# Final FFN block pair and final norm, split into two token halves on all engines, with the output store cut into pieces

A Trainium2 kernel in raw Bass, reviewed for correctness before it was run.

## The reference

~~~python
import math
import jax, jax.numpy as jnp
from jax import lax
import numpy as np
D_MODEL = 1024
BATCH = 1
SEQ = 512
DEPTH = 2
N_MIXERS = 2
N_A = (DEPTH + 1) // 2
N_B = DEPTH // 2
A_HEADS = 16
A_KV_HEADS = 4
A_GROUP = A_HEADS // A_KV_HEADS
A_HEAD_DIM = 64
A_QKV = A_HEADS * A_HEAD_DIM + 2 * A_KV_HEADS * A_HEAD_DIM
WINDOW = 128
BLK = 128
B_HEADS = 16
Q_LORA = 384
KV_LORA = 256
NOPE_DIM = 64
ROPE_DIM = 32
V_DIM = 64
B_IN = Q_LORA + KV_LORA + ROPE_DIM
ROPE_THETA = 10000.0
D_FF = int(math.ceil(8 * D_MODEL / 3 / 256) * 256)
EPS = 1e-6
NEG = -1e30
kernel_name = "hybrid_swa_sink_alibi_mla_swiglu_encoder"
def _rmsnorm(x, g):
    x32 = x.astype(jnp.float32)
    y = x32 * lax.rsqrt(jnp.mean(x32 * x32, axis=-1, keepdims=True) + EPS)
    return (y * g.astype(jnp.float32)).astype(x.dtype)
def _alibi_slopes(n):
    return jnp.asarray(2.0 ** (-8.0 * np.arange(1, n + 1) / n), dtype=jnp.float32)
def _band(t, nb):
    pad = [(0, 0), (BLK, BLK)] + [(0, 0)] * (t.ndim - 2)
    tp = jnp.pad(t, pad).reshape((t.shape[0], nb + 2, BLK) + t.shape[2:])
    return jnp.concatenate([tp[:, :-2], tp[:, 1:-1], tp[:, 2:]], axis=2)
def _windowed_gqa(h, pos, w_qkv, sink, w_o):
    B, S, _ = h.shape
    nb = S // BLK
    qkv = h @ w_qkv
    q, k, v = jnp.split(qkv, [A_HEADS * A_HEAD_DIM, A_HEADS * A_HEAD_DIM + A_KV_HEADS * A_HEAD_DIM], axis=-1)
    q = q.reshape(B, nb, BLK, A_KV_HEADS, A_GROUP, A_HEAD_DIM) * (A_HEAD_DIM ** -0.5)
    kb = _band(k.reshape(B, S, A_KV_HEADS, A_HEAD_DIM), nb)
    vb = _band(v.reshape(B, S, A_KV_HEADS, A_HEAD_DIM), nb)
    qi = jnp.arange(nb)[:, None] * BLK + jnp.arange(BLK)[None, :]
    ki = (jnp.arange(nb)[:, None] - 1) * BLK + jnp.arange(3 * BLK)[None, :]
    mask = (jnp.abs(qi[:, :, None] - ki[:, None, :]) <= WINDOW) & (ki >= 0)[:, None, :] & (ki < S)[:, None, :]
    qpos = pos.reshape(B, nb, BLK)
    kpos = _band(pos, nb)
    dist = jnp.abs(qpos[:, :, :, None] - kpos[:, :, None, :]).astype(jnp.float32)
    slopes = _alibi_slopes(A_HEADS).reshape(A_KV_HEADS, A_GROUP)
    scores = jnp.einsum('bnqkgd,bnskd->bnkgqs', q, kb).astype(jnp.float32)
    scores = scores - slopes[None, None, :, :, None, None] * dist[:, :, None, None]
    scores = jnp.where(mask[None, :, None, None], scores, NEG)
    sink_col = jnp.broadcast_to(sink.astype(jnp.float32).reshape(1, 1, A_KV_HEADS, A_GROUP, 1, 1),
                                scores.shape[:-1] + (1,))
    p = jax.nn.softmax(jnp.concatenate([scores, sink_col], axis=-1), axis=-1)[..., :-1]
    out = jnp.einsum('bnkgqs,bnskd->bnqkgd', p.astype(vb.dtype), vb)
    return out.reshape(B, S, A_HEADS * A_HEAD_DIM) @ w_o
def _rope(t, pos):
    half = ROPE_DIM // 2
    inv_freq = ROPE_THETA ** (-jnp.arange(half, dtype=jnp.float32) * 2.0 / ROPE_DIM)
    ang = pos.astype(jnp.float32)[:, :, None] * inv_freq[None, None, :]
    cos = jnp.cos(ang)[:, :, None, :]
    sin = jnp.sin(ang)[:, :, None, :]
    t32 = t.astype(jnp.float32)
    t1, t2 = t32[..., :half], t32[..., half:]
    return jnp.concatenate([t1 * cos - t2 * sin, t1 * sin + t2 * cos], axis=-1).astype(t.dtype)
def _mla(h, pos, w_in, g_q, g_kv, w_uq, w_ukv, w_o):
    B, S, _ = h.shape
    nb = S // BLK
    lat = h @ w_in
    cq, ckv, k_rope = jnp.split(lat, [Q_LORA, Q_LORA + KV_LORA], axis=-1)
    cq = _rmsnorm(cq, g_q)
    ckv = _rmsnorm(ckv, g_kv)
    q = (cq @ w_uq).reshape(B, S, B_HEADS, NOPE_DIM + ROPE_DIM)
    kv = (ckv @ w_ukv).reshape(B, S, B_HEADS, NOPE_DIM + V_DIM)
    q_nope, q_rope = q[..., :NOPE_DIM], q[..., NOPE_DIM:]
    k_nope, v = kv[..., :NOPE_DIM], kv[..., NOPE_DIM:]
    q_rope = _rope(q_rope, pos)
    k_rope = _rope(k_rope[:, :, None, :], pos)
    k = jnp.concatenate([k_nope, jnp.broadcast_to(k_rope, (B, S, B_HEADS, ROPE_DIM))], axis=-1)
    q = jnp.concatenate([q_nope, q_rope], axis=-1) * ((NOPE_DIM + ROPE_DIM) ** -0.5)
    qb = q.reshape(B, nb, BLK, B_HEADS, NOPE_DIM + ROPE_DIM).transpose(1, 0, 2, 3, 4)
    def attend(qblk):
        s = jnp.einsum('bqhd,bkhd->bhqk', qblk, k).astype(jnp.float32)
        p = jax.nn.softmax(s, axis=-1)
        return jnp.einsum('bhqk,bkhd->bqhd', p.astype(v.dtype), v)
    o = lax.map(attend, qb)
    o = o.transpose(1, 0, 2, 3, 4).reshape(B, S, B_HEADS * V_DIM)
    return o @ w_o
def _swiglu(h, w_gu, w_down):
    g, u = jnp.split(h @ w_gu, 2, axis=-1)
    return (jax.nn.silu(g) * u) @ w_down
def setup_inputs(seed: int = 0) -> dict:
    key = jax.random.key(seed)
    ks = jax.random.split(key, 20)
    def w(k, shape, fan_in):
        return jax.random.normal(k, shape, jnp.float32) * (fan_in ** -0.5)
    def gain(k, shape):
        return 1.0 + 0.02 * jax.random.normal(k, shape, jnp.float32)
    x = jax.random.normal(ks[0], (BATCH, SEQ, D_MODEL), jnp.float32)
    offset = jax.random.randint(ks[1], (BATCH, 1), 0, 1024, dtype=jnp.int32)
    positions = offset + jnp.arange(SEQ, dtype=jnp.int32)[None, :]
    return {
        "x": x,
        "positions": positions,
        "norm_mix": gain(ks[2], (DEPTH, D_MODEL)),
        "norm_ffn": gain(ks[3], (DEPTH, D_MODEL)),
        "a_w_qkv": w(ks[4], (N_A, D_MODEL, A_QKV), D_MODEL),
        "a_sink": 0.5 * jax.random.normal(ks[5], (N_A, A_HEADS), jnp.float32),
        "a_w_o": w(ks[6], (N_A, A_HEADS * A_HEAD_DIM, D_MODEL), A_HEADS * A_HEAD_DIM),
        "b_w_in": w(ks[7], (N_B, D_MODEL, B_IN), D_MODEL),
        "b_g_q": gain(ks[8], (N_B, Q_LORA)),
        "b_g_kv": gain(ks[9], (N_B, KV_LORA)),
        "b_w_uq": w(ks[10], (N_B, Q_LORA, B_HEADS * (NOPE_DIM + ROPE_DIM)), Q_LORA),
        "b_w_ukv": w(ks[11], (N_B, KV_LORA, B_HEADS * (NOPE_DIM + V_DIM)), KV_LORA),
        "b_w_o": w(ks[12], (N_B, B_HEADS * V_DIM, D_MODEL), B_HEADS * V_DIM),
        "ffn_w_gu": w(ks[13], (DEPTH, D_MODEL, 2 * D_FF), D_MODEL),
        "ffn_w_down": w(ks[14], (DEPTH, D_FF, D_MODEL), D_FF),
        "final_norm": gain(ks[15], (D_MODEL,)),
    }
def reference(x, positions, norm_mix, norm_ffn, a_w_qkv, a_sink, a_w_o, b_w_in, b_g_q, b_g_kv,
              b_w_uq, b_w_ukv, b_w_o, ffn_w_gu, ffn_w_down, final_norm):
    h = x
    for i in range(DEPTH):
        j = i // N_MIXERS
        hn = _rmsnorm(h, norm_mix[i])
        if i % N_MIXERS == 0:
            mix = _windowed_gqa(hn, positions, a_w_qkv[j], a_sink[j], a_w_o[j])
        else:
            mix = _mla(hn, positions, b_w_in[j], b_g_q[j], b_g_kv[j], b_w_uq[j], b_w_ukv[j], b_w_o[j])
        h = h + mix.astype(h.dtype)
        h = h + _swiglu(_rmsnorm(h, norm_ffn[i]), ffn_w_gu[i], ffn_w_down[i]).astype(h.dtype)
    return _rmsnorm(h, final_norm)
_drawn_inputs = setup_inputs
def setup_inputs(seed=0):
    import zlib
    import numpy as np
    out = dict(_drawn_inputs(seed))
    spreads = {}
    factors = {'norm_mix': 5.948,
     'norm_ffn': 2.866,
     'a_sink': 5.193,
     'b_g_q': 8.0,
     'b_g_kv': 8.0,
     'final_norm': 2.86}
    for name, (base, spread) in spreads.items():
        noise = np.random.default_rng([zlib.crc32(name.encode()), seed]).standard_normal(out[name].shape)
        drawn = base * np.exp(spread * noise) if base else spread * noise
        out[name] = __import__('jax').numpy.asarray(drawn.astype(out[name].dtype))
    for name, factor in factors.items():
        out[name] = (out[name] * factor).astype(out[name].dtype)
    return out
~~~

## The kernel before

This version passed the check below.

Parts that the change does not touch are left out, as marked.

~~~python
from contextlib import ExitStack
import numpy as np
import concourse.bass as bass
from concourse import mybir
F32 = mybir.dt.float32
F32R = mybir.dt.float32r
I32 = mybir.dt.int32
ALU = mybir.AluOpType
ACT = mybir.ActivationFunctionType
AX_X = mybir.AxisListType.X
P = 128
D = 1024
KD = D // P
T = 512
NT = T // P
HEADS = 16
GROUPS = 4
HG = HEADS // GROUPS
HD = 64
WINDOW = 128
QL, KVL, ROPE, NOPE = 384, 256, 32, 64
B_IN = QL + KVL + ROPE
QK = NOPE + ROPE
DFF = 2816
FB = DFF // P
HALF = FB // 2
EPS = 1e-6
MASKED = -1e36
SLOT = HALF * P
SA = 1 + 3 * P
C_K, C_V, C_Q, C_WOA = 0, 2, 4, 10
C_FFN0 = C_WOA + KD
C_HALF = 2 * HALF + KD
C_LAT = C_FFN0 + 2 * C_HALF
C_B = C_LAT + 4
C_WOB = C_B + 2 * GROUPS
C_FFN1 = C_WOB + KD
C_END = C_FFN1 + 2 * C_HALF
W_COLS = KD * P
W_DOWN = HALF * P
W_LAT = 2 * B_IN
W_UQ = QL // P * HG * QK
W_UKV = KVL // P * HG * 2 * HD
U_K, U_WOA = 0, 2
U_FFN0 = U_WOA + KD
U_B = U_FFN0 + 2 * C_HALF
U_WOB = U_B + 4 * GROUPS
U_FFN1 = U_WOB + KD
T_A = KD
A_KB = [(0, 2), (0, 3), (1, 3), (2, 2)]
A_T0 = [0, 2, 5, 8]
A_TG = 10
A_BLOCKS = GROUPS * NT
A_SCORE_BANKS = (0, 1, 2, 7)
# ... lines 55 to 58 left out
T_BPRE = T_A + A_TG * GROUPS
T_B = T_BPRE + 6
B_T = [[4, 5, 6, 7], [8, 9, 10, 11], [13, 14, 15, 17], [19, 20, 21, 22], [24, 25, 26, 27], [28, 29, 30, 31], [33, 34, 35, 37], [39, 40, 41, 42], [44, 45, 46, 47], [48, 49, 50, 51], [53, 54, 55, 57], [59, 60, 61, 62], [64, 65, 66, 67], [68, 69, 70, 71], [72, 73, 74, 75], [76, 77, 78, 79]]
B_Q = [[0, 1, 2, 3], [12, 16, 18, 23], [32, 36, 38, 43], [52, 56, 58, 63]]
T_FIN = T_B + 5 * HG * GROUPS
B_PROJ_Q = [[0, 1, 2, 3], [8, 9, 10, 11], [14, 16, 18, 19], [22, 24, 26, 27]]
B_PROJ_K = [[4, 6], [12, 13], [20, 21], [28, 29]]
B_PROJ_V = [[5, 7], [15, 17], [23, 25], [30, 31]]
B_FREED = [(1, 1), (1, 2), (1, 3), (1, 4), (0, 1), (0, 2), (0, 3), (0, 4), (1, 5), (1, 6), (1, 7), (1, 8), (0, 5), (0, 6), (1, 9), (0, 7), (1, 10), (0, 8), (1, 11), (1, 12), (0, 9), (0, 10), (1, 13), (0, 11), (1, 14), (0, 12), (1, 15), (1, 16), (0, 13), (0, 14), (0, 15), (0, 16)]
O_NORM0, O_A = 0, 1
O_NORM1 = O_A + 4 * GROUPS
O_B = O_NORM1 + 1
O_NORM3 = O_B + 2 * GROUPS
S_A = 16
S_B = S_A + 16 * GROUPS
INV_FREQ = np.float32(10000.0) ** (-np.arange(16, dtype=np.float32) * np.float32(2.0) / np.float32(32))
ROUND = 12582912.0
SLOPES = [float(np.float32(2.0 ** (-8.0 * (i + 1) / HEADS))) for i in range(HEADS)]
TAB_STEPS = 21
LRS_KV, LRS_Q = 6, 7
# ... lines 79 to 86 left out
def build(nc, x, positions, norm_mix, norm_ffn, a_w_qkv, a_sink, a_w_o, b_w_in, b_g_q, b_g_kv,
          b_w_uq, b_w_ukv, b_w_o, ffn_w_gu, ffn_w_down, final_norm, out):
    ctx = ExitStack()
    with ctx:
# ... lines 91 to 179 left out
        banks = [ctx.enter_context(nc.psum_tensor(f"bank{i}", [P, T], F32)) for i in range(8)]
        lat_banks = [banks[3], banks[4], banks[0], banks[4], banks[3]]
        def sem(name):
            return ctx.enter_context(nc.semaphore(name))
# ... lines 184 to 249 left out
        lat_q_ready = sem("lat_q_ready")
        lat_kv_ready = sem("lat_kv_ready")
        lsq_ready = sem("lsq_ready")
        kv_sq_ready = sem("kv_sq_ready")
        lrms_ready = sem("lrms_ready")
        lrs_step = sem("lrs_step")
        latn_ready = sem("latn_ready")
        rope_v = sem("rope_v")
        krope_hi = sem("krope_hi")
        krope_ready = sem("krope_ready")
        krope_pool = sem("krope_pool")
        silu_ready = sem("silu_ready")
        silu_rs_ready = sem("silu_rs_ready")
        f_hi_ready = sem("f_hi_ready")
        f_ready = sem("f_ready")
        out_ready = [sem("out_ready_v"), sem("out_ready_a")]
        out_sent = sem("out_sent")
        def wait(eng, s, value):
            eng.wait_ge(s, value)
            if not isinstance(value, int):
                eng.nop(nofuse=True)
        def wait_on(eng, s, value):
            eng.wait_ge(s, value)
        def f(ap):
            return ap.bitcast(F32)
        def raw_part(s, cols, kv):
            w = w_raw[s][:, 0:cols]
            return w if not kv else w.rearrange("p (b c d) -> p b c d", c=2, d=HD)
        def split_part(w, s, cols, kv):
            w = w[s][:, 0:cols]
            return w if not kv else w.rearrange("p (c b d) -> p b c d", c=2, d=HD)
        class Norm:
            def __init__(self, number, gain, block_sem, block_base, tiles, sums, o_index):
                self.number, self.gain, self.base = number, gain, KD * number
                self.block_sem, self.block_base = block_sem, block_base
                self.sq, self.ss = tiles
                self.sums, self.o_index = sums, o_index
        K_ORDER = [6, 7, 4, 5, 0, 1, 2, 3]
        K_HALVES = (slice(W_COLS // 2, W_COLS), slice(0, W_COLS // 2))
        later = (sq1, ss1)
        U_DOWN0 = U_FFN0 + C_HALF + 2 * HALF
        U_DOWN1 = U_FFN1 + C_HALF + 2 * HALF
        norms = [
            Norm(0, 0, None, None, (None, None), sums_n[:], O_NORM0),
            Norm(1, 2, proj_free, U_WOA, later, banks[4][:, 0:8], O_NORM1),
            Norm(2, 1, proj_free, U_DOWN0, later, banks[0][:, 0:8], None),
            Norm(3, 3, proj_free, U_WOB, later, banks[4][:, 0:8], O_NORM3),
            Norm(4, None, proj_free, U_DOWN1, later, banks[5][:, 0:8], None)]
        qkv_v = a_w_qkv[0].rearrange("(k p) (j n) -> p k j n", p=P, n=P)
        v_v = a_w_qkv[0].rearrange("(k p) n -> p k n", p=P)
        wo_v = [w[0].rearrange("(k p) (m n) -> p k m n", p=P, n=P) for w in (a_w_o, b_w_o)]
        gu_v = [ffn_w_gu[i].rearrange("(k p) (j n) -> p k j n", p=P, n=P) for i in range(2)]
        down_v = [ffn_w_down[i].rearrange("(k p) (m n) -> p k m n", p=P, n=P) for i in range(2)]
        in_v = b_w_in[0].rearrange("(k p) n -> p k n", p=P)
# ... lines 304 to 307 left out
        def _(sp):
            def load(c2, s, src, cols):
                if not (isinstance(c2, int) and c2 == 0):
                    wait(sp, w_ready, 2 * c2 + s - 1)
                dst = w_raw[s][:, 0:src.shape[1] * cols].rearrange("p (k n) -> p k n", n=cols)
                sp.dma_start(dst, src).then_inc(w_in[s], 16)
            xv = x[0].rearrange("(t p) d -> p t d", p=P)
            for t in range(NT):
                sp.dma_start(x_n[:, t, :], xv[:, t, :]).then_inc(x_in[t], 16)
            def load_gain(i, g, landed):
                with nc.allow_non_contiguous_dma(reason="gains by partition"):
                    sp.dma_start(gains[:, i, :, 0], g.rearrange("(k p) -> p k", p=P)).then_inc(landed, 16)
            load_gain(0, norm_mix[0], gain_in)
            load(0, 0, qkv_v[:, :, 8, :], P)
            load(0, 1, qkv_v[:, :, 9, :], P)
            for i in range(2):
                sp.dma_start(q01_raw[i][:].rearrange("p (k n) -> p k n", n=P), qkv_v[:, :, i, :]).then_inc(q01_in[i], 16)
            sp.dma_start(pos_k[:], positions[0].partition_broadcast(P)).then_inc(near_in, 16)
            with nc.allow_non_contiguous_dma(reason="positions by partition"):
                sp.dma_start(pos_q[:], positions[0].rearrange("(t p) -> p t", p=P)).then_inc(near_in, 16)
            sp.dma_start(sink_in[:], a_sink[0].partition_broadcast(P)).then_inc(near_in, 16)
            for s in range(2):
                load(C_V // 2, s, v_v[:, 4 * s:4 * s + 4, (HEADS + GROUPS) * HD:], GROUPS * HD)
            for i, g in enumerate((norm_mix[1], norm_ffn[0], norm_ffn[1])):
                load_gain(i + 1, g, small_in)
            with nc.allow_non_contiguous_dma(reason="gains by partition"):
                sp.dma_start(g_q[:], b_g_q[0].rearrange("(k p) -> p k", p=P)).then_inc(small_in, 16)
                sp.dma_start(g_kv[:], b_g_kv[0].rearrange("(k p) -> p k", p=P)).then_inc(small_in, 16)
            sp.wait_ge(ks_ready, 2)
            for src, dst in ((ks_hi, kx_hi), (ks_lo, kx_lo)):
                for half in range(2):
                    there, here = slice((1 - half) * HD, (2 - half) * HD), slice(half * HD, (half + 1) * HD)
                    sp.dma_start(f(dst[there, :, :]), f(src[here, :, :])).then_inc(kx_in, 16)
            for g in range(1, GROUPS):
                for s in range(2):
# ... lines 343 to 357 left out
            load_wo(0, C_WOA)
            sp.wait_ge(w_used, C_WOA + 1)
            with nc.allow_non_contiguous_dma(reason="positions by partition"):
                sp.dma_start(pos_r[:], positions[0].rearrange("(t p) -> p t", p=P)).then_inc(pos_in, 16)
            load_ffn(0, C_FFN0)
            for i in range(4):
                load(C_LAT // 2 + i // 2, i % 2, in_v[:, 2 * i:2 * i + 2, :], B_IN)
            with sp.Fori(0, GROUPS) as g:
                load(C_B // 2 + g, 0, uq_v[:, :, g, :], HG * QK)
                load(C_B // 2 + g, 1, ukv_v[:, :, g, :], HG * 2 * HD)
            load_wo(1, C_WOB)
            sp.wait_ge(w_used, C_WOB + 1)
            sp.dma_start(g_fin[:], final_norm.rearrange("(k n) -> k n", n=P).partition_broadcast(P)) \
                .then_inc(gfin_in, 16)
            load_ffn(1, C_FFN1)
            ov = out[0].rearrange("(t p) d -> p t d", p=P)
            for t in range(NT):
                sp.wait_ge(out_ready[t % 2], t // 2 + 1)
                sp.dma_start(ov[:, t, :], out_n[:, t, :]).then_inc(out_sent, 16)
            sp.wait_ge(out_sent, 16 * NT)
        @block.gpsimd
        def _(pool):
            def w_split_hi(c2, s, cols, kv=False):
                wait(pool, w_in[s], 16 * c2 + 16)
                if not (isinstance(c2, int) and c2 == 0):
                    wait(pool, w_used, 2 * c2 + s - 1)
                pool.tensor_scalar(split_part(w_hi, s, cols, kv), raw_part(s, cols, kv), 1.0, 1.0, ALU.mult, ALU.mult) \
                    .then_inc(w_hi_ready, 1)
            def sum_squares(n, m, b, first=False):
                wait(pool, sq_ready, n.base + m + 1)
                if first:
                    if n.number > 1:
                        pool.wait_ge(st_done, n.number - 1)
                    pool.tensor_scalar(n.ss[:], n.sq[:, b, :], 1.0, 1.0, ALU.mult, ALU.mult).then_inc(ss_ready, 1)
                else:
                    wait(pool, ss_ready, n.base + m)
                    pool.tensor_tensor(n.ss[:], n.ss[:], n.sq[:, b, :], ALU.add).then_inc(ss_ready, 1)
            pool.memset(sums_n[:], 1.0).then_inc(ss_ready, KD)
            pool.memset(ident[:], 0.0).then_inc(pool_consts, 1)
            pool.wait_ge(pool_consts, 1)
            pool.affine_select(out=ident[:], in_=ident[:], compare_op=ALU.not_equal, fill=1.0, base=0,
# ... lines 399 to 405 left out
            pool.wait_ge(near_in, 3 * 16)
            pool.wait_ge(rs_n_ready, 1)
            for qb in range(NT):
                k0, nk = A_KB[qb]
                pool.tensor_tensor(dist_i[:, qb, 0:nk * P], pos_k[:, k0 * P:(k0 + nk) * P],
                                   pos_q[:, qb:qb + 1].to_broadcast([P, nk * P]), ALU.subtract).then_inc(near_p, 1)
            for s in range(2):
                w_split_hi(C_V // 2, s, 4 * GROUPS * HD)
# ... lines 414 to 423 left out
            def a_sink_column(b):
                pool.tensor_copy(s_a[:, b % 2, :, 0:1],
                                 minus_sink[:, b // NT * HG:(b // NT + 1) * HG].unsqueeze(2)).then_inc(sinkcol_ready, 1)
            pool.wait_ge(near_p, 3 * NT)
            pool.wait_ge(vec_consts, 2)
# ... lines 429 to 505 left out
            def ffn_half(layer, half, n, next_cols):
                c2 = ((C_FFN0, C_FFN1)[layer] + half * C_HALF) // 2
                j0 = (2 * layer + half) * HALF
                def hidden(j, cols, first=False, second=False):
                    if not second:
                        w_split_hi(c2 + j + 1, 0, cols)
# ... lines 512 to 519 left out
                        w_split_hi(c2 + j + 1, 1, cols)
                hidden(0, W_COLS, first=half == 0)
                hidden(1, W_COLS, second=half == 0)
                with pool.Fori(2, HALF - 1) as j:
                    hidden(j, W_COLS)
                hidden(HALF - 1, W_DOWN)
                def pair(i, cols, first=False):
                    for s in range(2):
                        if cols:
                            w_split_hi(c2 + HALF + 1 + i, s, cols)
                        if n is not None:
                            sum_squares(n, 2 * i + s, s, first=first and s == 0)
                pair(0, W_DOWN, first=True)
                with pool.Fori(1, KD // 2 - 1) as i:
                    pair(i, W_DOWN)
                pair(KD // 2 - 1, next_cols)
            wo_phase(norms[1], C_WOA)
            ffn_half(0, 0, None, W_COLS)
            pool.wait_ge(pos_in, 16)
            for i in range(ROPE // 2):
                pool.memset(inv_f[:, i:i + 1], float(INV_FREQ[i])).then_inc(pool_consts, 1)
            ffn_half(0, 1, norms[2], W_LAT)
            w_split_hi(C_LAT // 2 + 1, 0, W_LAT)
            w_split_hi(C_LAT // 2 + 1, 1, W_LAT)
            w_split_hi(C_B // 2, 0, W_UQ)
            w_split_hi(C_B // 2, 1, W_UKV, kv=True)
            pool.wait_ge(lrs_step, LRS_KV)
            for t in range(NT):
                view = lat[:, t, QL:QL + KVL]
                pool.tensor_scalar(view, view, lat_stat[:, 2, NT + t:NT + t + 1], 1.0, ALU.mult, ALU.mult) \
                    .then_inc(latn_ready, 1)
            pool.wait_ge(pt_free, T_BPRE + 6)
            pool.wait_ge(latn_ready, NT)
            for hd in (2, 3):
# ... lines 554 to 566 left out
            def b_w_hi(g, s):
                cols = W_COLS if g == GROUPS else (W_UQ, W_UKV)[s]
                w_split_hi(C_B // 2 + g, s, cols, kv=cols == W_UKV and g < GROUPS)
            def o_split(pair):
                pool.wait_ge(o_read, 2 * pair + 2)
                pool.tensor_scalar(ot_hi[:, pair, :], o_sum[:], 1.0, 1.0, ALU.mult, ALU.mult).then_inc(o_rounded, 1)
                pool.wait_ge(o_rounded, pair + 1)
                pool.tensor_tensor(ot_lo[:, pair, :], o_sum[:], f(ot_hi[:, pair, :]), ALU.subtract).then_inc(o_free, 1)
            def b_w_rest(g, s):
                c2 = C_B // 2 + g
                cols = W_COLS if g == GROUPS else (W_UQ, W_UKV)[s]
                kv = s == 1 and g < GROUPS
                pool.wait_ge(w_hi_ready, 2 * c2 + s + 1)
                pool.wait_ge(w_ready, 2 * c2 + s)
                pool.tensor_tensor(split_part(w_lo, s, cols, kv), raw_part(s, cols, kv), f(split_part(w_hi, s, cols, kv)),
                                   ALU.subtract).then_inc(w_ready, 1)
            b_w_hi(1, 0)
            normalise(0, 0)
# ... lines 585 to 649 left out
        def _(act):
# ... lines 651 to 815 left out
            act.wait_ge(small_in, 5 * 16)
            def wo_phase(n):
                with act.Fori(0, KD // 2) as i:
                    for s in range(2):
                        split_x(n, 2 * i + s, s)
                rms(n)
            def ffn_half(layer, half, n):
                u0 = (U_FFN0, U_FFN1)[layer] + half * C_HALF
                j0 = (2 * layer + half) * HALF
                with act.Fori(0, HALF) as j:
                    wait(act, proj_free, u0 + 2 * j + 1)
                    act.activation(gate_s[:], gate_t[:], ACT.Silu).then_inc(silu_ready, 1)
                    wait(act, proj_free, u0 + 2 * j + 2)
                    act.activation(f_hi[:, j, :], hid[:], ACT.Copy).then_inc(f_hi_ready, 1)
                if n is not None:
                    with act.Fori(0, KD // 2) as i:
                        for s in range(2):
                            split_x(n, 2 * i + s, s, h_fin[:, s, :] if n.gain is None else None)
            wo_phase(norms[1])
            ffn_half(0, 0, None)
            act.wait_ge(tab_v, TAB_STEPS)
            act.activation(half_sin[:], ang[:], ACT.Sin, scale=0.5).then_inc(tab_a, 1)
            act.activation(sin_n[:, :, 16:32], ang[:], ACT.Sin).then_inc(tab_a, 1)
            ffn_half(0, 1, norms[2])
            for t in range(NT):
                if t == 2:
                    rms(norms[2])
                if t < NT - 1:
                    act.wait_ge(lat_done, t + 1)
                else:
                    act.wait_ge(w_used, C_LAT + 4)
                act.activation(lat[:, t, 0:QL], banks[2 * t][:, 0:QL], ACT.Copy).then_inc(lat_q_ready, 1)
            def b_pt_hi(unit, dst, scale):
                wait(act, pt_done, unit + 1)
                act.activation(dst, lat_banks[unit - T_BPRE][:], ACT.Copy, scale=scale).then_inc(pt_hi_ready, 1)
            b_pt_hi(T_BPRE, cq_hi[:, 0, :], g_q[:, 0:1])
            b_pt_hi(T_BPRE + 1, cq_hi[:, 1, :], g_q[:, 1:2])
# ... lines 853 to 859 left out
            act.wait_ge(lrs_step, 2)
            act.activation(lat_stat[:, 1, :], lat_stat[:, 0, :], ACT.Sqrt).then_inc(lrms_ready, 1)
            def b_q_out(g, t):
                if t == 0 and g:
                    act.wait_ge(pt_done, T_B + B_Q[g - 1][3] + 1)
                u = B_PROJ_Q[g][t]
                act.wait_ge(proj_done, u + 1)
                act.activation(q_n[:, t, :], banks[6 + u % 2][:, 0:HG * QK], ACT.Copy,
                               scale=q_scale[:, t:t + 1]).then_inc(q_out_ready, 1)
            def b_k_hi(g, i):
                u = B_PROJ_K[g][i]
# ... lines 871 to 874 left out
            def b_q_hi(g, hd):
                u = T_B + B_Q[g][hd]
                act.wait_ge(pt_done, u + 1)
                act.activation(bq_hi[0:QK, hd, :], banks[3 + u % 2][0:QK, :], ACT.Copy).then_inc(pt_hi_ready, 1)
            bv_v = bv[:].rearrange("p t n d -> p (t n d)").rearrange("p (x c d) -> p x c d", c=4, d=HD)
            def b_v_hi(g, i):
# ... lines 881 to 1025 left out
                    pt_hi(hd, 2)
                    expo(hd + 1, 3)
                    o_shift(hd - 1)
                    pt_hi(hd, 3)
                    hd = HG * g + 3
                    pt_hi(hd, 0)
                    pt_hi(hd, 1)
                    o_shift(hd - 1)
                    pt_hi(hd, 2)
                    pt_hi(hd, 3)
            o_shift(HEADS - 1)
            o_hi(HEADS // 2 - 1)
            wo_phase(norms[3])
            ffn_half(1, 0, None)
            ffn_half(1, 1, norms[4])
            rms(norms[4])
            act.wait_ge(rs_n_ready, 5)
            act.wait_ge(pt_free, T_FIN + KD)
            for t in (1, 3):
                act.activation(out_n[:, t, :], out_n[:, t, :], ACT.Copy, scale=rs_n[:, 2 * t:2 * t + 1]) \
                    .then_inc(out_ready[1], 1)
        @block.tensor
        def _(pe):
            def product(o, lh, ll, rh, rl, start, stop, mark=False):
                first = pe.matmul(o, ll, rh, start=start, stop=False)
                if mark:
                    first.then_inc(w_used, 1)
                pe.matmul(o, lh, rl, start=False, stop=False)
                return pe.matmul(o, lh, rh, start=False, stop=stop)
            def w_block(s, cols, k):
                return w_hi[s][:, k * cols:(k + 1) * cols], w_lo[s][:, k * cols:(k + 1) * cols]
            def project(c2, s, unit, unit_base, src_hi, src_lo, blocks=KD, ready=None):
                pe.wait_ge(w_ready, 2 * c2 + s + 1)
                if not (isinstance(unit_base, int) and unit + unit_base < 2):
                    pe.wait_ge(proj_free, unit_base + unit - 1)
                for k in range(blocks):
                    if ready is not None:
                        pe.wait_ge(*ready(k))
                    wh, wl = w_block(s, P, k)
                    last = product(banks[6 + unit % 2][:], wh, wl, src_hi[:, k, :], src_lo[:, k, :],
                                   k == 0, k == blocks - 1)
                last.then_inc(w_used, 1)
            def wo_part(c0, u0, s, ks, mark=False):
                if ks[0] == 0:
                    pe.wait_ge(w_ready, c0 + s + 1)
                    pe.wait_ge(proj_free, u0 + s - 1)
                if ks[-1] < KD - 1:
                    pe.wait_ge(o_free, O_B + ks[-1] + 1)
                for k in ks:
                    wh, wl = w_block(s, P, k)
                    last = product(banks[6 + s][:], wh, wl, ot_hi[:, k, :], ot_lo[:, k, :], k == 0, k == KD - 1,
                                   mark and k == ks[0])
                if ks[-1] == KD - 1:
                    last.then_inc(w_used, 1)
            def sum_partitions(n):
                pe.wait_ge(ss_ready, n.base + KD)
                for t in range(NT):
                    last = pe.matmul(n.sums[:, 2 * t:2 * t + 2], n.ss[:, t * P:(t + 1) * P], ones[:],
                                     start=True, stop=True)
                last.then_inc(st_done, 1)
            def spread(n):
                pe.wait_ge(rs_n_ready, n.number + 1)
                if n.o_index:
                    pe.wait_ge(o_free, n.o_index)
# ... lines 1090 to 1094 left out
            def k_block(pos, s):
# ... lines 1096 to 1099 left out
                if pos == KD // 2:
                    pe.wait_ge(w_ready, s + 1)
                pe.wait_ge(x_ready, pos + 1)
                wh, wl = w_block(s, P, k)
# ... lines 1104 to 1300 left out
            def ffn_half(layer, half, n, fin=None):
# ... lines 1302 to 1304 left out
                if n is not None:
                    def part(c, bank, blocks):
                        if blocks[0] == 0:
                            pe.wait_ge(w_ready, 2 * c2 + c + 1)
                            pe.wait_ge(proj_free, u0 if bank >= 6 else u0 - 1)
                        for k in blocks:
                            pe.wait_ge(x_ready, n.base + k + 1)
                            wh, wl = w_block(c % 2, P, k)
                            last = product(banks[bank][:], wh, wl, x_hi[:, k, :], x_lo[:, k, :],
# ... lines 1314 to 1316 left out
                    part(1, 1, range(KD - 3))
                    part(0, 0, [KD - 1]).then_inc(w_used, 1)
                    sum_partitions(n)
                    part(1, 1, [KD - 3, KD - 2, KD - 1]).then_inc(w_used, 1)
                    part(2, 6, range(KD // 2))
                    spread(n)
                    part(2, 6, range(KD // 2, KD)).then_inc(w_used, 1)
                    part(3, 7, range(KD)).then_inc(w_used, 1)
                else:
                    for j in range(2):
                        for s in range(2):
                            project(c2 + j, s, s, u0 + 2 * j, x_hi, x_lo)
                with pe.Fori(2, HALF) as j:
                    for s in range(2):
                        project(c2 + j, s, s, u0 + 2 * j, x_hi, x_lo)
                def down(i, s, first=False):
                    project(c2 + HALF + i, s, s, u0 + 2 * HALF + 2 * i, f_hi, f_lo, blocks=HALF,
                            ready=(lambda k: (f_ready, j0 + k + 1)) if first else None)
                def turn(m0, s):
                    pe.wait_ge(proj_free, U_DOWN1 + m0 + s + 1)
                    pe.wait_ge(pt_free, T_FIN + m0 + s - 1)
                    for t in range(NT):
                        last = pe.transpose(banks[3 + s][:, t * P:(t + 1) * P], h_fin[:, s, t * P:(t + 1) * P], ident[:])
                    last.then_inc(pt_done, 1)
                down(0, 0, first=True)
                down(0, 1)
                if fin:
                    turn(0, 0)
                with pe.Fori(1, KD // 2) as i:
                    down(i, 0)
                    if fin:
                        turn(2 * i - 2, 1)
                    down(i, 1)
                    if fin:
                        turn(2 * i, 0)
                if fin:
                    turn(KD - 2, 1)
                    sum_partitions(norms[4])
            wo_phase(C_WOA, U_WOA, O_A + 4 * GROUPS)
            ffn_half(0, 0, norms[1])
            ffn_half(0, 1, None)
            for c in range(4):
                pe.wait_ge(w_ready, C_LAT + c + 1)
                for t in range(NT):
                    if c == 0 and t == NT - 1:
                        pe.wait_ge(proj_free, U_B)
                    if c == 3 and t == 2:
                        pe.wait_ge(lat_q_ready, 1)
                        sum_partitions(norms[2])
                    for kk in range(2):
                        k = 2 * c + kk
                        if t == 0:
                            pe.wait_ge(x_ready, norms[2].base + k + 1)
                        wh, wl = w_block(c % 2, B_IN, kk)
                        xh, xl = x_hi[:, k, t * P:(t + 1) * P], x_lo[:, k, t * P:(t + 1) * P]
# ... lines 1372 to 1374 left out
                    if c == 3 and t < NT - 1:
                        last.then_inc(lat_done, 1)
                last.then_inc(w_used, 1)
            def lat_turn(b, ts):
                for t in ts:
                    last = pe.transpose(lat_banks[b][:, t * P:(t + 1) * P], lat[:, t, b * P:(b + 1) * P], ident[:])
                if ts[-1] == NT - 1:
                    last.then_inc(pt_done, 1)
            pe.wait_ge(lat_q_ready, 3)
            pe.wait_ge(lat_kv_ready, 3)
# ... lines 1385 to 1390 left out
            def proj_bank(u):
                if u >= 2:
                    by_act, count = B_FREED[u - 2]
                    pe.wait_ge(q_out_ready if by_act else proj_free, count if by_act else U_B + count)
                return banks[6 + u % 2]
            def b_q(g, t, first=False, mark=False):
                if t == 0:
                    pe.wait_ge(w_ready, C_B + 2 * g + 1)
                u = B_PROJ_Q[g][t]
                bank = proj_bank(u)
                for k in range(QL // P):
                    if first:
                        pe.wait_ge(pt_free, T_BPRE + k + 1)
                    wh, wl = w_block(0, HG * QK, k)
                    ch, cl = cq_hi[:, k, t * P:(t + 1) * P], cq_lo[:, k, t * P:(t + 1) * P]
# ... lines 1406 to 1652 left out
        def _(dve):
# ... lines 1654 to 1899 left out
            def ffn_half(layer, half, n, next_cols, mid=None):
                c2 = ((C_FFN0, C_FFN1)[layer] + half * C_HALF) // 2
                j0 = (2 * layer + half) * HALF
                def hidden(j, cols, first=False, second=False):
                    if not second:
                        w_split_lo(c2 + j + 1, 0, cols)
                    if first:
                        invert_n(norms[2 * layer + 1])
                        w_split_lo(c2 + j + 1, 1, cols)
                        take_rs_t(norms[2 * layer + 1])
                    wait(dve, w_used, 2 * c2 + 2 * j + 1)
                    if not (isinstance(j, int) and j0 + j == 0):
                        wait(dve, silu_ready, j0 + j)
                    dve.tensor_tensor(gate_t[:], banks[0 if first else 6][:], rs_t[:], ALU.mult).then_inc(proj_free, 1)
                    if first:
                        w_split_lo(c2 + j + 2, 0, cols)
                    else:
                        w_split_lo(c2 + j + 1, 1, cols)
                    wait(dve, w_used, 2 * c2 + 2 * j + 2)
                    wait(dve, silu_rs_ready, j0 + j + 1)
                    if not (isinstance(j, int) and j0 + j == 0):
                        wait(dve, f_ready, j0 + j)
                    dve.tensor_tensor(hid[:], banks[1 if first else 7][:], gate_s[:], ALU.mult).then_inc(proj_free, 1)
                    wait(dve, f_hi_ready, j0 + j + 1)
                    dve.tensor_tensor(f_lo[:, j, :], hid[:], f(f_hi[:, j, :]), ALU.subtract).then_inc(f_ready, 1)
                hidden(0, W_COLS, first=half == 0)
                hidden(1, W_COLS, second=half == 0)
# ... lines 1927 to 1929 left out
                if mid is not None:
                    mid()
                def turned(m, s):
                    wait(dve, pt_done, T_FIN + m + 1)
                    dve.tensor_tensor(out_n_v[:, :, m, :], banks[3 + s][:].rearrange("p (t n) -> p t n", t=NT),
                                      g_fin[:, m, :].unsqueeze(1).to_broadcast([P, NT, P]), ALU.mult) \
                        .then_inc(pt_free, 1)
                final = n is not None and n.gain is None
                def pair(i, cols):
                    for s in range(2):
                        m = 2 * i + s
                        if final and not (isinstance(i, int) and i == 0):
                            wait(dve, pt_done, T_FIN + m - 1)
                            wait(dve, sq_ready, n.base + m - 1)
                        add_to_h(c2, s, m, 2 * c2 + 2 * HALF + m + 1, h_fin[:, s, :] if final else None)
                        if cols:
                            w_split_lo(c2 + HALF + 1 + i, s, cols)
                        if final:
                            if not (isinstance(i, int) and i == 0 and s == 0):
                                turned(m - 1, 1 - s)
                        elif n is not None:
                            split_x_lo(n, m)
                pair(0, W_DOWN)
                with dve.Fori(1, KD // 2 - 1) as i:
                    pair(i, W_DOWN)
                pair(KD // 2 - 1, next_cols)
                if final:
                    turned(KD - 1, 1)
            tab = [0]
            def step(ins):
                tab[0] += 1
                ins.then_inc(tab_v, 1)
                dve.wait_ge(tab_v, tab[0])
            def angles():
                dve.wait_ge(pool_consts, 2 + ROPE // 2)
                step(dve.tensor_copy(pos_f[:], pos_r[:]))
                for t in range(NT):
                    step(dve.tensor_scalar(ang[:, t, :], inv_f[:], pos_f[:, t:t + 1], None, ALU.mult))
                step(dve.tensor_scalar(turns[:], ang[:], float(1.0 / (2.0 * np.pi)), None, ALU.mult))
                step(dve.tensor_scalar(turns[:], turns[:], ROUND, None, ALU.add))
                step(dve.tensor_scalar(turns[:], turns[:], ROUND, None, ALU.subtract))
                step(dve.tensor_scalar(turns_hi[:], turns[:], 1.0 / 2048.0, None, ALU.mult))
                step(dve.tensor_scalar(turns_hi[:], turns_hi[:], ROUND, None, ALU.add))
# ... lines 1973 to 2000 left out
            for t in range(NT):
# ... lines 2002 to 2005 left out
                else:
                    dve.wait_ge(w_used, C_LAT + 4)
                dve.tensor_copy(lat[:, t, QL:B_IN], banks[2 * t + 1][:, 0:B_IN - QL]).then_inc(lat_kv_ready, 1)
                if t < NT - 1:
# ... lines 2010 to 2258 left out
                    pt_lo(hd, 2)
                    inv(hd + 1, 3)
                    o_add(hd - 1)
                    pt_lo(hd, 3)
                    hd = HG * g + 3
                    pt_lo(hd, 0)
                    pt_lo(hd, 1)
                    o_add(hd - 1)
                    pt_lo(hd, 2)
                    pt_lo(hd, 3)
            o_add(HEADS - 1)
            o_lo(HEADS // 2 - 1)
            wo_phase(norms[3], C_WOB)
            ffn_half(1, 0, None, W_COLS)
            ffn_half(1, 1, norms[4], 0)
            invert_n(norms[4])
            dve.wait_ge(rs_n_ready, 5)
            dve.wait_ge(pt_free, T_FIN + KD)
            for t in (0, 2):
                dve.tensor_scalar(out_n[:, t, :], out_n[:, t, :], rs_n[:, 2 * t:2 * t + 1], None, ALU.mult) \
                    .then_inc(out_ready[0], 1)
_INS = ["x", "positions", "norm_mix", "norm_ffn", "a_w_qkv", "a_sink", "a_w_o", "b_w_in", "b_g_q", "b_g_kv",
        "b_w_uq", "b_w_ukv", "b_w_o", "ffn_w_gu", "ffn_w_down", "final_norm"]
def kernel(**inputs):
    import concourse.bacc as bacc
    from concourse.bass_utils import run_bass_kernel_spmd as run
    nc = bacc.Bacc("TRN2", target_bir_lowering=False, num_devices=1)
    arrays, args = {}, []
    for name in _INS:
        a = np.ascontiguousarray(inputs[name])
        arrays[f"in_{name}"] = a
        args.append(nc.dram_tensor(f"in_{name}", a.shape, mybir.dt.from_np(a.dtype), kind="ExternalInput").ap())
    args.append(nc.dram_tensor("out_0", (1, T, D), F32, kind="ExternalOutput").ap())
    build(nc, *args)
    r = run(nc, [arrays], core_ids=[0])
    return r.results[0]["out_0"]
~~~

## The change

The tail of the kernel is serial: the last down-projection block, its transpose, the square sums, the final RMS statistic, the scaling and the store. The change splits block 7 into two 256-token halves in banks 7 and 6, so that tokens 0–255 are normalised and stored while the PE still works on tokens 256–511. For the second half, the square sums of blocks 0–6 are reduced early and parked in `ms_n[:, 2, 4:8]`, so only block 7's squares remain to be added. A throwaway Sqrt brings the activation table in ahead of time, and the last two token tiles are stored in column halves.

~~~diff
--- before.py
+++ after.py
@@ -261,8 +261,9 @@
         silu_ready = sem("silu_ready")
         silu_rs_ready = sem("silu_rs_ready")
         f_hi_ready = sem("f_hi_ready")
         f_ready = sem("f_ready")
+        early_ready = sem("early_ready")
         out_ready = [sem("out_ready_v"), sem("out_ready_a")]
         out_sent = sem("out_sent")
         def wait(eng, s, value):
             eng.wait_ge(s, value)
@@ -284,8 +285,13 @@
                 self.block_sem, self.block_base = block_sem, block_base
                 self.sq, self.ss = tiles
                 self.sums, self.o_index = sums, o_index
         K_ORDER = [6, 7, 4, 5, 0, 1, 2, 3]
+        LAST = KD - 1
+        T_HALVES = (slice(0, T // 2), slice(T // 2, T))
+        OUT_HALVES = (slice(0, D // 2), slice(D // 2, D))
+        LAST_BANKS, LAST_TURNS = (7, 6), (4, 2)
+        late_sums = (banks[0][:, 0:4], banks[1][:, 0:4])
         K_HALVES = (slice(W_COLS // 2, W_COLS), slice(0, W_COLS // 2))
         later = (sq1, ss1)
         U_DOWN0 = U_FFN0 + C_HALF + 2 * HALF
         U_DOWN1 = U_FFN1 + C_HALF + 2 * HALF
@@ -370,12 +376,16 @@
             sp.dma_start(g_fin[:], final_norm.rearrange("(k n) -> k n", n=P).partition_broadcast(P)) \
                 .then_inc(gfin_in, 16)
             load_ffn(1, C_FFN1)
             ov = out[0].rearrange("(t p) d -> p t d", p=P)
-            for t in range(NT):
-                sp.wait_ge(out_ready[t % 2], t // 2 + 1)
+            for t in range(2):
+                sp.wait_ge(out_ready[t], 1)
                 sp.dma_start(ov[:, t, :], out_n[:, t, :]).then_inc(out_sent, 16)
-            sp.wait_ge(out_sent, 16 * NT)
+            for piece, cols in enumerate(OUT_HALVES):
+                for t in (2, 3):
+                    sp.wait_ge(out_ready[t % 2], 2 + piece)
+                    sp.dma_start(ov[:, t, cols], out_n[:, t, cols]).then_inc(out_sent, 16)
+            sp.wait_ge(out_sent, 16 * (2 + 4))
         @block.gpsimd
         def _(pool):
             def w_split_hi(c2, s, cols, kv=False):
                 wait(pool, w_in[s], 16 * c2 + 16)
@@ -531,9 +541,16 @@
                             sum_squares(n, 2 * i + s, s, first=first and s == 0)
                 pair(0, W_DOWN, first=True)
                 with pool.Fori(1, KD // 2 - 1) as i:
                     pair(i, W_DOWN)
-                pair(KD // 2 - 1, next_cols)
+                if next_cols:
+                    pair(KD // 2 - 1, next_cols)
+                else:
+                    sum_squares(n, LAST - 1, 0)
+                    first = T_HALVES[0]
+                    pool.wait_ge(sq_ready, n.base + LAST + 1)
+                    pool.wait_ge(ss_ready, n.base + LAST)
+                    pool.tensor_tensor(n.ss[:, first], n.ss[:, first], n.sq[:, 1, first], ALU.add).then_inc(ss_ready, 1)
             wo_phase(norms[1], C_WOA)
             ffn_half(0, 0, None, W_COLS)
             pool.wait_ge(pos_in, 16)
             for i in range(ROPE // 2):
@@ -827,9 +844,9 @@
                     act.activation(gate_s[:], gate_t[:], ACT.Silu).then_inc(silu_ready, 1)
                     wait(act, proj_free, u0 + 2 * j + 2)
                     act.activation(f_hi[:, j, :], hid[:], ACT.Copy).then_inc(f_hi_ready, 1)
                 if n is not None:
-                    with act.Fori(0, KD // 2) as i:
+                    with act.Fori(0, KD // 2 - (n.gain is None)) as i:
                         for s in range(2):
                             split_x(n, 2 * i + s, s, h_fin[:, s, :] if n.gain is None else None)
             wo_phase(norms[1])
             ffn_half(0, 0, None)
@@ -1037,14 +1054,25 @@
             o_hi(HEADS // 2 - 1)
             wo_phase(norms[3])
             ffn_half(1, 0, None)
             ffn_half(1, 1, norms[4])
-            rms(norms[4])
-            act.wait_ge(rs_n_ready, 5)
-            act.wait_ge(pt_free, T_FIN + KD)
-            for t in (1, 3):
-                act.activation(out_n[:, t, :], out_n[:, t, :], ACT.Copy, scale=rs_n[:, 2 * t:2 * t + 1]) \
-                    .then_inc(out_ready[1], 1)
+            split_x(norms[4], LAST - 1, 0, h_fin[:, 0, :])
+            act.wait_ge(rs_n_ready, 4)
+            act.activation(ms_n[:, 1, :], ms_n[:, 0, :], ACT.Sqrt)
+            for half in range(2):
+                cols = T_HALVES[half]
+                act.wait_ge(proj_free, U_DOWN1 + LAST + half + 1)
+                act.wait_ge(ss_ready, norms[4].base + LAST - 1)
+                act.activation(norms[4].sq[:, 1, cols], h_fin[:, 1, cols], ACT.Square).then_inc(sq_ready, 1)
+                c = slice(4 * half, 4 * half + 4)
+                act.wait_ge(ms_ready, 5 + half)
+                act.activation(ms_n[:, 1, c], ms_n[:, 0, c], ACT.Sqrt).then_inc(rms_n, 1)
+                act.wait_ge(rs_n_ready, 5 + half)
+                act.wait_ge(pt_free, T_FIN + KD + half)
+                t = 2 * half + 1
+                for piece in ((slice(0, D),), OUT_HALVES)[half]:
+                    act.activation(out_n[:, t, piece], out_n[:, t, piece], ACT.Copy, scale=rs_n[:, 2 * t:2 * t + 1]) \
+                        .then_inc(out_ready[1], 1)
         @block.tensor
         def _(pe):
             def product(o, lh, ll, rh, rl, start, stop, mark=False):
                 first = pe.matmul(o, ll, rh, start=start, stop=False)
@@ -1341,18 +1369,59 @@
                 down(0, 0, first=True)
                 down(0, 1)
                 if fin:
                     turn(0, 0)
-                with pe.Fori(1, KD // 2) as i:
+                with pe.Fori(1, KD // 2 - (fin is not None)) as i:
                     down(i, 0)
                     if fin:
                         turn(2 * i - 2, 1)
                     down(i, 1)
                     if fin:
                         turn(2 * i, 0)
                 if fin:
-                    turn(KD - 2, 1)
-                    sum_partitions(norms[4])
+                    last_pair(c2 + HALF + KD // 2 - 1, down, turn)
+            def last_pair(c2, down, turn):
+                def block_half(half, ks):
+                    for k in ks:
+                        wh, wl = w_block(1, P, k)
+                        last = product(banks[LAST_BANKS[half]][:, 0:T // 2], wh, wl, f_hi[:, k, T_HALVES[half]],
+                                       f_lo[:, k, T_HALVES[half]], k == 0, k == HALF - 1)
+                    return last
+                def sums(dst, tile, ts):
+                    for i, t in enumerate(ts):
+                        last = pe.matmul(dst[:, 2 * i:2 * i + 2], tile[:, t * P:(t + 1) * P], ones[:],
+                                         start=True, stop=True)
+                    last.then_inc(st_done, 1)
+                def late(half):
+                    pe.wait_ge(proj_free, U_DOWN1 + LAST + half + 1)
+                    if half == 0:
+                        pe.wait_ge(pt_free, T_FIN + LAST - 1)
+                    for i in range(2):
+                        t = 2 * half + i
+                        last = pe.transpose(banks[LAST_TURNS[half]][:, i * P:(i + 1) * P],
+                                            h_fin[:, 1, t * P:(t + 1) * P], ident[:])
+                    last.then_inc(pt_done, 1)
+                    if half == 0:
+                        pe.wait_ge(ss_ready, norms[4].base + KD)
+                        sums(late_sums[0], norms[4].ss, (0, 1))
+                    else:
+                        pe.wait_ge(sq_ready, norms[4].base + KD + 1)
+                        sums(late_sums[1], norms[4].sq[:, 1, :], (2, 3))
+                down(KD // 2 - 1, 0)
+                turn(LAST - 3, 1)
+                pe.wait_ge(w_ready, 2 * c2 + 2)
+                pe.wait_ge(proj_free, U_DOWN1 + LAST - 1)
+                block_half(0, range(6))
+                turn(LAST - 1, 0)
+                block_half(0, range(6, HALF)).then_inc(w_used, 1)
+                pe.wait_ge(proj_free, U_DOWN1 + LAST)
+                pe.wait_ge(ss_ready, norms[4].base + LAST)
+                block_half(1, range(2))
+                sums(norms[4].sums[:, 4:8], norms[4].ss, (2, 3))
+                block_half(1, range(2, 5))
+                late(0)
+                block_half(1, range(5, HALF)).then_inc(w_used, 1)
+                late(1)
             wo_phase(C_WOA, U_WOA, O_A + 4 * GROUPS)
             ffn_half(0, 0, norms[1])
             ffn_half(0, 1, None)
             for c in range(4):
@@ -1951,11 +2020,62 @@
                             split_x_lo(n, m)
                 pair(0, W_DOWN)
                 with dve.Fori(1, KD // 2 - 1) as i:
                     pair(i, W_DOWN)
-                pair(KD // 2 - 1, next_cols)
                 if final:
-                    turned(KD - 1, 1)
+                    last_pair(c2, turned)
+                else:
+                    pair(KD // 2 - 1, next_cols)
+            def last_pair(c2, turned):
+                def turned_half(half):
+                    dve.wait_ge(pt_done, T_FIN + KD + half)
+                    dve.tensor_tensor(out_n_v[:, 2 * half:2 * half + 2, LAST, :],
+                                      banks[LAST_TURNS[half]][:, 0:T // 2].rearrange("p (t n) -> p t n", t=2),
+                                      g_fin[:, LAST, :].unsqueeze(1).to_broadcast([P, 2, P]), ALU.mult) \
+                        .then_inc(pt_free, 1)
+                def add_half(half):
+                    dve.wait_ge(w_used, 2 * c2 + 2 * HALF + KD + half)
+                    dve.tensor_tensor(h_fin[:, 1, T_HALVES[half]], h[:, LAST, T_HALVES[half]],
+                                      banks[LAST_BANKS[half]][:, 0:T // 2], ALU.add).then_inc(proj_free, 1)
+                def finish(half):
+                    c = slice(4 * half, 4 * half + 4)
+                    dve.wait_ge(st_done, 5 + half)
+                    if half == 0:
+                        dve.tensor_scalar(ms_n[:, 0, c], late_sums[half], 1.0 / D, EPS, ALU.mult, ALU.add) \
+                            .then_inc(ms_ready, 1)
+                    else:
+                        dve.scalar_tensor_tensor(ms_n[:, 0, c], late_sums[half], 1.0 / D, ms_n[:, 2, c],
+                                                 ALU.mult, ALU.add).then_inc(ms_ready, 1)
+                    dve.wait_ge(rms_n, 5 + half)
+                    rs_stepped(dve.reciprocal(rs_n[:, c], ms_n[:, 1, c]))
+                    rs_stepped(dve.tensor_tensor(ms_n[:, 2, c], ms_n[:, 0, c], rs_n[:, c], ALU.mult))
+                    rs_stepped(dve.scalar_tensor_tensor(ms_n[:, 2, c], ms_n[:, 2, c], -0.5, rs_n[:, c],
+                                                        ALU.mult, ALU.mult))
+                    dve.scalar_tensor_tensor(rs_n[:, c], ms_n[:, 2, c], 1.5, rs_n[:, c], ALU.add, ALU.mult) \
+                        .then_inc(rs_n_ready, 1)
+                    dve.wait_ge(rs_n_ready, 5 + half)
+                    dve.wait_ge(pt_free, T_FIN + KD + half)
+                    t = 2 * half
+                    for piece in ((slice(0, D),), OUT_HALVES)[half]:
+                        dve.tensor_scalar(out_n[:, t, piece], out_n[:, t, piece], rs_n[:, 2 * t:2 * t + 1], None,
+                                          ALU.mult).then_inc(out_ready[0], 1)
+                dve.wait_ge(pt_done, T_FIN + LAST - 2)
+                dve.wait_ge(sq_ready, norms[4].base + LAST - 2)
+                add_to_h(c2, 0, LAST - 1, 2 * c2 + 2 * HALF + LAST, h_fin[:, 0, :])
+                turned(LAST - 2, 1)
+                turned(LAST - 1, 0)
+                dve.wait_ge(sq_ready, norms[4].base + LAST - 1)
+                add_half(0)
+                dve.wait_ge(st_done, 4)
+                dve.wait_ge(rs_n_ready, 4)
+                dve.tensor_scalar(ms_n[:, 2, 4:8], norms[4].sums[:, 4:8], 1.0 / D, EPS, ALU.mult, ALU.add) \
+                    .then_inc(early_ready, 1)
+                dve.wait_ge(early_ready, 1)
+                turned_half(0)
+                finish(0)
+                add_half(1)
+                turned_half(1)
+                finish(1)
             tab = [0]
             def step(ins):
                 tab[0] += 1
                 ins.then_inc(tab_v, 1)
@@ -2270,14 +2390,8 @@
             o_lo(HEADS // 2 - 1)
             wo_phase(norms[3], C_WOB)
             ffn_half(1, 0, None, W_COLS)
             ffn_half(1, 1, norms[4], 0)
-            invert_n(norms[4])
-            dve.wait_ge(rs_n_ready, 5)
-            dve.wait_ge(pt_free, T_FIN + KD)
-            for t in (0, 2):
-                dve.tensor_scalar(out_n[:, t, :], out_n[:, t, :], rs_n[:, 2 * t:2 * t + 1], None, ALU.mult) \
-                    .then_inc(out_ready[0], 1)
 _INS = ["x", "positions", "norm_mix", "norm_ffn", "a_w_qkv", "a_sink", "a_w_o", "b_w_in", "b_g_q", "b_g_kv",
         "b_w_uq", "b_w_ukv", "b_w_o", "ffn_w_gu", "ffn_w_down", "final_norm"]
 def kernel(**inputs):
     import concourse.bacc as bacc
~~~

## The check

The check is the build for the chip, then a run in the instruction-level simulator with its race detector on. The run must end, and the outputs must be finite and agree with the reference within bounds. The ways it can end:

A. it passes
B. a data race: two accesses to the same memory (SBUF, PSUM or DRAM) that nothing orders, a PSUM bank conflict among them
C. a semaphore race: a wait that different increments can meet, or an increment or clear that is not ordered with a wait and can change what the wait sees
D. deadlock or hang: instructions wait on each other for ever, whether the build finds the cycle, the simulator stops, or the run times out
E. NaN or inf turns up in an output or on the way
F. wrong values: finite, but they differ from the reference by more than the check allows
G. a read of memory that was never written or still holds another tile's data, or an access out of bounds
H. the build refuses the kernel: no space, an operand or instruction that the hardware rules do not allow, or a check of the builder such as low-precision accumulation
I. the chip stops the program with an error

## The review, before the run

Constants: KD = 8, LAST = 7, HALF = 11, `norms[4].base` = 32. The final down units start at U_DOWN1 = 146.

**Loop bounds.** PE runs `Fori(1, 3)`, ACT `Fori(0, 3)`, and Pool and DVE stop after pair 2. Blocks 0–5 go through the loops and 6 and 7 through the new code. PE turns are m = 0 | 1, 2 | 3, 4, then `turn(LAST - 3, 1)` = 5 and `turn(LAST - 1, 0)` = 6. DVE has turned 0–4 when its `last_pair` starts, then does 5 and 6. Other callers have `fin` None or a gain, so their trips are unchanged.

**Counts.**
- `w_used`: block 6 gives +7, the halves +8 and +9. `add_half` waits for `KD + half`, and PE's advanced `c2` and DVE's plain `c2` agree.
- `proj_free`: +7, +8, +9. ACT and PE wait for `U_DOWN1 + LAST + half + 1`, which is +8 and +9.
- `pt_done` and `pt_free`: seven turns, then T_FIN+8 and T_FIN+9, as waited.
- `sq_ready`: 39 after block 6, then 40 and 41. Pool waits for 40, PE `late(1)` for 41.
- `ss_ready`: 39, then 40. The early sums wait for 39, `late(0)` for 40.
- `st_done`: Pool's `n.number - 1` guard implies 3 before this norm, so 4, 5, 6.
- `rs_n_ready`: the old wait for 5 implies 4 before; `ms_ready` and `rms_n` presumably match.
- `out_ready`: each reaches 3. Six DMAs match `16 * (2 + 4)`.

**Deadlock.** Half 0 needs PE `late(0)`, which needs `add_half(0)` and Pool's half add, which needs ACT's Square. All these lie ahead of any wait on half 1's own counts. `add_half(1)` follows `finish(0)`, whose `st_done` 5 precedes the rest of `block_half(1, ...)`. ACT's half 1 Square follows its t = 1 scaling, which needs only `rs_n_ready` 5 and T_FIN+8. No cycle.

**PSUM.** Bank 7 waits for block 5 to be freed (+6), bank 6 for block 6 (+7), bank 4 for `turned(5)` (T_FIN+6). Banks 0, 1 and 2 were last used well before, and bank 5 takes only the early sums. No foreign `start` lands in bank 6 or 7 while its group is open. Every DVE read follows the PE increment for that bank, and PE is then on another bank.

**SBUF reuse.** `h_fin[:, 1]` is rewritten after `sq_ready` 38 and `pt_done` T_FIN+7, past both readers of block 5. `sq[:, 1]` is rewritten after `ss_ready` 38. Pool adds into `ss[:, 0:256]` while PE may read `ss[:, 256:512]`: disjoint. `ms_n[:, 2, 4:8]` is written after `rs_n_ready` 4 and fenced by `early_ready`; `finish(0)` touches columns 0:4 only. DMAs of t = 0, 1 do not overlap the half 1 writes to t = 2, 3.

**Numerics.** Half 1 computes late/D + (early/D + EPS), with EPS counted once. The Newton step is r(1.5 − 0.5·ms·r²). Columns 0:4 are tokens 0–255, and `rs_n[:, 2 * t:2 * t + 1]` matches.

**Least trust.** `act.activation(ms_n[:, 1, :], ms_n[:, 0, :], ACT.Sqrt)` has no increment. DVE later overwrites `ms_n[:, 0, 0:4]`. The order comes only through the next ACT instruction: Square, `sq_ready` 40, Pool, `ss_ready` 40, PE, `st_done` 5. The Trainium skill's PSUM page calls ScalarE's queue strict FIFO, so the later increment should cover the earlier read. Its input holds norm 3's values, fully written and positive.

Second, `late(1)` feeds `sq` to a matmul that only ever took `ss`. Pool adds the two without the `f()` cast used elsewhere for float32r operands, so they most likely share a dtype. The helper `rs_stepped` and semaphores `ms_ready` and `rms_n` sit in omitted lines; their use is consistent with the visible counts.

A 0.85, B 0.05, C 0.01, D 0.03, E 0.01, F 0.01, G 0.01, H 0.03, I 0.00

Forecast: A.

## The result

The version passed the check. It also gave the right result on a Trainium2 chip.

## Which parts matter

Each of these was run through the same check:

- the change without its part at lines 1041 to 1046 (from `rms(norms[4])`) of the kernel before: deadlocked ("DeadlockException: Deadlock detected! / simulate(): machine quiescent with 41 timeline(s) still parked — deadlock: /   core 0 I-1607: parked on SemWait { wait: SyncWait { sync_type: semaphore, id: 152, ant_name: Some("sq_ready"), wait_mode: sem_ge_imm, wait_value: Some(39), wait_reg: None }, receive_overhead_ns: 8 }")
- the change without its part at lines 1345 to 1354 (from `with pe.Fori(1, KD // 2) as i:`) of the kernel before: deadlocked ("DeadlockException: Deadlock detected! / simulate(): machine quiescent with 11 timeline(s) still parked — deadlock: /   core 0 I-2808: parked on SemWait { wait: SyncWait { sync_type: semaphore, id: 155, ant_name: Some("ms_ready"), wait_mode: sem_ge_imm, wait_value: Some(5), wait_reg: None }, receive_overhead_ns: 8 }")
- the change without its part at lines 1955 to 2279 (from `pair(KD // 2 - 1, next_cols)`) of the kernel before: failed with a data race ("RaceCondition: Single-core race (core 0) / WRITE(ms_n_64) without proper synchronization with prior op READ(ms_n_64) which is Activation instruction #547, but this WRITE is only synchronized with Activation instructions through #546. / Prior Instruction I-2803 : ACT Activation wait:S[rs_n_ready]>=4 out=[dt.float32@ms_n_64_set+8:[[24, 128], [1, 8]]] in=[dt.float32@ms_n_64_set:[[24, 128], [1, 8]], 0, 1, 0] func=ActivationFunctionType.Sqrt ")

## Why

The new tail works because each engine's last-pair code was rewritten to match the other engines' counts. The three runs with a part left out show this for ACT, PE and DVE.

**ACT part left out.** Pool's `sum_squares(n, LAST - 1, 0)` waits for `sq_ready` at 32 + 6 + 1 = 39. Earlier in ACT's code, its shortened `Fori(0, KD // 2 - (n.gain is None))` makes three trips of two squares and ends at 38. The old ACT tail holds no further Square for block 6. The run stopped on exactly `sq_ready` at 39. In the full change `split_x(norms[4], LAST - 1, 0, h_fin[:, 0, :])` supplies it.

**PE part left out.** The old tail ends in one `sum_partitions`, so `st_done` stops at 4. DVE reaches `finish(0)` and waits for 5. The first `ms_ready` increment of the new tail stands behind that wait. ACT's `act.wait_ge(ms_ready, 5 + half)`, the wait the tool printed, therefore never ends. The new PE code gives three increments: early sums (4), `late(0)` (5) and `late(1)` (6).

**DVE part left out.** This run shows the most delicate order. The throwaway `act.activation(ms_n[:, 1, :], ms_n[:, 0, :], ACT.Sqrt)` signals nothing. With the old DVE tail, a write to `ms_n` was ordered with ACT only through instruction #546, one short of that Sqrt at #547. The write is most likely in `invert_n`, whose body is left out. Counting gives the likely reason for the gap. The early sums now supply `st_done` 4, and they need only `ss_ready` 39, which follows ACT's square of block 6, ahead of the Sqrt in ACT's code.

In the full change DVE writes `ms_n[:, 0, 0:4]` only after `st_done` 5. That needs `ss_ready` 40, hence `sq_ready` 40, hence ACT's Square of block 7's first half, which stands after the Sqrt on the same queue. So the late increment covers the silent read.

**Where the early statistic is parked.** DVE writes `ms_n[:, 2, 4:8]` after `st_done` 4, when the Sqrt is not yet covered. This is safe because the rows differ. The tool's operands put the Sqrt's input at offset 0 and its output at +8, eight elements each, while row 2 begins at 16. Parking the value in `ms_n[:, 0, 4:8]` would have put an uncovered write onto the Sqrt's input (not run). `finish(0)` touches columns 0:4 only, so the parked value survives until `finish(1)` folds it in.

**PSUM.** The groups for block 7 stay open in banks 7 and 6 while transposes and sums are placed between their pieces. Those go to bank 3 (`turn(LAST - 1, 0)`), bank 5 (the early sums) and banks 4 and 0 (`late(0)`); `late(1)`, which uses banks 2 and 1, comes after both groups are closed. The Trainium skill's PSUM page says a starting matmul clears the written-bits of the whole bank in the quadrants it touches. Sums placed in the free columns of bank 6 while its group was open would therefore have spoiled it (not run).

**Numerics.** Half 1 uses late/D + (early/D + EPS), so EPS enters once and blocks 0–7 are each counted once.

**Not settled.** No run removes the `early_ready` wait, the Pool half-add or the store pieces separately. `rs_stepped`, `add_to_h` and `invert_n` are not visible. No timing is shown, so any gain in speed is open.

## On a chip

The result states that this version also gave the right values on a Trainium2 chip, so correctness there does not rest on the simulator alone. How many runs that was is not shown, and a simulator pass does not establish that the early Sqrt brings the table load forward or that the tail is faster; nothing shown measures either.

## The review in hindsight

The forecast was right, and the deciding step was the trace of the silent Sqrt: "Square, `sq_ready` 40, Pool, `ss_ready` 40, PE, `st_done` 5". The run with the old DVE tail raced on that very instruction, with coverage ending one ACT instruction short. That confirms the danger, and the pass of the full change with the race detector on agrees with the chain that closes it.

The counts were also borne out: block 6's square brings `sq_ready` to 39, and three `st_done` increments run from 4 to 6. Both missing-part deadlocks stop where those counts say they must.

One step was thinner than it should have been. For `ms_n[:, 2, 4:8]` the review named `rs_n_ready` 4 and `early_ready`, but did not say that this write happens before the Sqrt is covered. Against the Sqrt it is safe there only because it lies in another row. The line `dve.wait_ge(st_done, 4)` shows this, and the conclusion did not change.

## What to carry to other kernels

When a ScalarE instruction carries no increment, find the next signalling engine instruction (not a nop) on its queue and check that every later conflicting access from another engine waits on something derived from that one; the race in the run with the old DVE tail was a single ACT instruction short. DMA queues do not complete in order, and a later DMA that runs on fewer engines says nothing about the earlier one's other engines, so this does not carry over to them unchecked. When a reduction is split so that a semaphore's next count arrives earlier, recheck every wait on that count, because it now proves less than before. When a loop is shortened by a trip on several engines, count each engine's replacement code against the others' waits: with one engine's part missing, two of the three runs deadlocked and the third raced.
